# A change to a kernel

A Trainium2 kernel in raw Bass. Each change is traced through the code before it is run; then its result is given, and at the end why.

## The inputs

From the reference program:

~~~python
D_MODEL = 2048
BATCH = 1
SEQ = 256
DEPTH = 1
MEM_LEN = 256
HEAD_DIM = 128
MOBA_HEADS = 8
MOBA_BLOCK = 256
MOBA_TOPK = 3
MOBA_Q_CHUNK = 16
DIL_CONFIGS = ((128, 1), (512, 4), (2048, 16))
DIL_HEADS_PER_GROUP = 4
MEM_HEADS = 4
MEM_HEAD_DIM = 256
ROPE_THETA = 10000.0
RMS_EPS = 1e-6
NEG = -1e30
N_BRANCH = 3
W_A = MOBA_HEADS * HEAD_DIM
W_B_QKV = len(DIL_CONFIGS) * DIL_HEADS_PER_GROUP * HEAD_DIM
W_B_OUT = DIL_HEADS_PER_GROUP * HEAD_DIM
W_M = MEM_HEADS * MEM_HEAD_DIM
IN_SPLITS = (W_A, W_A, W_A, W_A, W_B_QKV, W_B_QKV, W_B_QKV, W_B_OUT, W_M, W_M, N_BRANCH * D_MODEL)
IN_WIDTH = sum(IN_SPLITS)
D_MIX = D_MODEL
D_LRU = D_MIX // 2
D_RET = D_MIX - D_LRU
LRU_BLOCKS = 8
LRU_BLOCK_W = D_LRU // LRU_BLOCKS
CONV_W = 4
LRU_C = 8.0
RET_HEADS = 8
RET_HD = D_RET // RET_HEADS
CHUNK = 128
ROPE_BASE = 10000.0
D_FF = ((8 * D_MODEL + 3 * 256 - 1) // (3 * 256)) * 256
EPS = 1e-6
D_IN = 2 * D_LRU + 4 * D_RET
_drawn_inputs = setup_inputs
def setup_inputs(seed=0):
    out = dict(first_inputs(seed))
    for name, value in second_inputs(seed + 1).items():
        if name != "x":
            out[name + "_2"] = value
    return out
def setup_inputs(seed=0):
    import zlib
    import numpy as np
    out = dict(_drawn_inputs(seed))
    spreads = {}
    factors = {'norm_in_g': 4.155,
     'norm_mem_g': 8.0,
     'ln1_w_2': 2.993,
     'conv_b_2': 9.186,
     'gate_a_b_2': 64.0,
     'gate_x_b_2': 64.0,
     'ret_gn_w_2': 6.805,
     'ln2_w_2': 3.998,
     'final_norm_w_2': 7.622}
    for name, (base, spread) in spreads.items():
        noise = np.random.default_rng([zlib.crc32(name.encode()), seed]).standard_normal(out[name].shape)
        drawn = base * np.exp(spread * noise) if base else spread * noise
        out[name] = __import__('jax').numpy.asarray(drawn.astype(out[name].dtype))
    for name, factor in factors.items():
        out[name] = (out[name] * factor).astype(out[name].dtype)
    return out
~~~

## The kernel

This version passes the check below. Parts that the changes do not touch are left out, as marked.

~~~python
from contextlib import ExitStack
import numpy as np
import concourse.bass as bass
from concourse import mybir
ALU = mybir.AluOpType
ACT = mybir.ActivationFunctionType
F32 = mybir.dt.float32
F32R = mybir.dt.float32r
BF16 = mybir.dt.bfloat16
AX = mybir.AxisListType.X
P = 128
S = 256
NT = S // P
D = 2048
KC = D // P
NW = 512
HD = 128
EPS = 1e-6
SLOTS = 4
KIB = 1024
SBUF0 = 16640
QUAD = NW // HD
# ... lines 23 to 27 left out
class Walk:
# ... lines 29 to 45 left out
    def step(self, *names):
# ... lines 47 to 49 left out
        before = dict(self.n)
# ... lines 51 to 69 left out
def build(nc, x, mem, w_in, w_mkv, w_pa, w_pb, w_pm, w_out, fin1_g, w_in2, w_out2, w_gate, w_up, w_down,
          fin2_g, gate_a, gate_x, vecs, consts_d, decay_d, spill, out):
    ctx = ExitStack()
    with ctx:
        def at(name, shape, dt, kib):
            return nc.alloc_sbuf_tensor_at(name, shape, dt, offset=SBUF0 + int(kib * KIB))
        def sem(name):
            return ctx.enter_context(nc.semaphore(name))
# ... lines 78 to 86 left out
        x_tok = at("x_tok", [P, NT, D], F32, 120)
        mem_tok = at("mem_tok", [P, NT, D], F32, 136)
        qmT = at("qmT", [P, 8, S], F32, 136)
        zmT = at("zmT", [P, 8, S], F32, 144)
# ... lines 91 to 93 left out
        qaT, kaT, va, zaT = (
# ... lines 95 to 99 left out
        zbT = at("zbT", [P, QUAD, S], F32, 156)
# ... lines 101 to 120 left out
        FC = w_down.shape[0] // P
        ffT_lo = at("ffT_lo", [P, FC, S], F32R, 48)
        ffT_hi = at("ffT_hi", [P, FC, S], F32R, 140)
        g_row1 = at("g_row1", [P, D], F32, 176)
# ... lines 125 to 132 stand in the diff
        lru_a, lru_root, lru_y, gelu = (lt_b[:, k] for k in range(4))
        stage = at("stage", [P, NT, NW], F32, 191)
        tmp = at("tmp", [P, NT, NW], F32, 195)
        sq_out = at("sq_out", [P, D], BF16, 195)
# ... lines 137 to 158 left out
        R = {name: dict(r=small[:, 88 + 6 * k:90 + 6 * k], half=small[:, 90 + 6 * k:92 + 6 * k],
# ... lines 160 to 177 left out
        ps = ctx.enter_context(nc.psum_tensor("ps", [P, 8 * NW], F32))
        def bank(b, lo=0, hi=NW):
            return ps[:, b * NW + lo:b * NW + hi]
        raw_in = [sem(f"raw_in{k}") for k in range(SLOTS)]
        hi_ready = sem("hi_ready")
        lo_ready = sem("lo_ready")
        w_used = sem("w_used")
        acc_free = [sem("acc_free0"), sem("acc_free1")]
        z_tanh = sem("z_tanh")
        z_made, b_out, b_in, b_hi, b_used = (sem(n) for n in ("z_made", "b_out", "b_in", "b_hi", "b_used"))
# ... lines 188 to 195 stand in the diff
            sem(n) for n in ("l_sq", "l_arg", "l_conv", "l_gate", "l_own", "l_tanh", "l_nt", "l_sqrt", "l_y", "l_hi", "l_lo"))
        sq_done, n_mean, n_root, r_made = sem("sq_done"), sem("n_mean"), sem("n_root"), sem("r_made")
        h_made, out_scaled, out_made = sem("h_made"), sem("out_scaled"), [sem("out_made0"), sem("out_made1")]
# ... lines 199 to 204 stand in the diff
        spilled, in_h2, stored = sem("spilled"), sem("in_h2"), sem("stored")
        x_added, row_made = sem("x_added"), sem("row_made")
        t0_done, t0_hi, t0_lo = (sem(n) for n in ("t0_done", "t0_hi", "t0_lo"))
        acc_done, rows_added, sums_made, part_made, rows_sq, rows_root, rows_inv, rows_scaled = (
            sem(n) for n in ("acc_done", "rows_added", "sums_made", "part_made", "rows_sq", "rows_root", "rows_inv", "rows_scaled"))
        pool_c, vec_ps, cols_ready, lam_abs, lam_e, lam_ready = (
            sem(n) for n in ("pool_c", "vec_ps", "cols_ready", "lam_abs", "lam_e", "lam_ready"))
        A0, B0 = 0, 4 * 1024
        QB, KB, VB, ZB = B0, B0 + 1536, B0 + 3072, B0 + 4608
        QM, ZM, GT = ZB + 512, ZB + 512 + 1024, ZB + 512 + 2048
        NG = D // NW
        NF = w_gate.shape[1] // NW
        def mem_unit(h):
# ... lines 218 to 240 stand in the diff
            while h >= len(chunks(tiles[i])):
                i, h = i + 1, h - len(chunks(tiles[i]))
            tiles[i].setdefault(key, {}).setdefault(h, []).append(f)
# ... lines 244 to 250 stand in the diff
        def masks(unit, t):
            m = unit["mask"][t]
            tiles = consts[:, C_MASK:C_END].rearrange("p (m c) -> p m c", c=P)
            if m == "dil0":
                return tiles[:, M_DIL + 1:M_DIL + 6:2, :]
            if m == "dil1":
                return tiles[:, M_DIL:M_DIL + 6, :]
            n = len(unit["blocks"][t])
# ... lines 259 to 262 left out
        def tiles_attention():
            out_ = [dict(w=w_in, col=QM + NW * n, x="x", post=("turn", qmT, n * QUAD)) for n in range(2)]
            out_ += [dict(w=w_in, col=ZM + NW * n, x="x", post=("siluT", zmT, n * QUAD)) for n in range(2)]
            for half in range(2):
                c = A0 + half * NW
                four = [dict(w=w_in, col=c, x="x", post=("rope", qaT[half], 0)),
# ... lines 269 to 281 left out
        def tiles_merge(n):
            out_ = [dict(w=w_in, col=n * NW + (GT + b * D), x="x", post=("gate", b)) for b in (2, 0, 1)]
# ... lines 284 to 287 left out
        def tiles_two():
            out_ = []
# ... lines 290 to 311 left out
        def cut_pair(tiles, trip=None):
# ... lines 313 to 318 left out
        def tiles_out():
            one, two = res_tiles(w_out, "m", x1, 0, what="u")
            three, four = res_tiles(w_out, "m", x1, 1, what="u")
# ... lines 322 to 337 left out
        def res_tiles(weight, x, dst, k=0, hcs=HCS, what=""):
            return [dict(w=weight, col=(k * 2 + m) * NW, x=x, hcs=hcs, post=("res", dst, k * 2 + m, what)) for m in range(2)]
        def tiles_out2():
            one, two = res_tiles(w_out2, "y2", h2, 0, what="u2")
            three, four = res_tiles(w_out2, "y2", h2, 1, what="u2")
            one, two, three, four = far(one, None), far(two, 36), far(three, 37), far(four, 38)
# ... lines 344 to 478 left out
        def _(act):
# ... lines 480 to 495 left out
            def tile_squares(prev):
                _, dst, n, what = prev["post"]
                act.wait_ge(sq_done, w.n["sq"])
                to = sq_out if what == "out" else sq_res
# ... lines 500 to 507 left out
            def job_hi(q, hi, factors):
                pair = q % 2
                act.wait_ge(tx_done[pair], w(f"j{pair}", 1))
                for c in range(QUAD):
                    kc = q * QUAD + c
                    ins = nc.scalar.activation(hi[:, kc], bank(4 + 2 * pair, c * S, (c + 1) * S), ACT.Copy,
                                               scale=factors[:, kc:kc + 1])
                ins.then_inc(tx_hi[pair], 1)
                w.step(f"j{pair}", f"h{pair}")
            def unit_exp(unit):
                act.wait_ge(u_max, unit["n"] + 1)
                for t in range(NT):
                    a, n = sb_at(unit, t)
                    src = scores[:, a:a + n] if unit["mask"] else ps[:, unit["s_at"][t]:unit["s_at"][t] + n]
# ... lines 522 to 545 stand in the diff
                nc.scalar.activation(yT_hi[:, kc:kc + n], y_tok[:, 0:n], ACT.Copy, scale=0.5).then_inc(u_hi, 1)
            def ret_hi(n):
                act.wait_ge(r_yT, n + 1)
                nc.scalar.activation(y2T_hi[:, 8 + n], bank(ret_y_bank(n), 0, S), ACT.Copy, scale=gn_half[:, n:n + 1]).then_inc(r_hi, 1)
# ... lines 550 to 555 left out
            def lru_tanh(n):
# ... lines 557 to 561 left out
                nc.scalar.activation(lru_t, bank(7, 0, S), ACT.Tanh, scale=0.5, bias=gab_half[:, n:n + 1]).then_inc(l_own, 1)
# ... lines 563 to 572 left out
            def post(prev, done):
# ... lines 574 to 576 left out
                if kind[0] in ("take", "silu", "siluT", "gate", "ffg"):
                    act.wait_ge(w_used, w("g", SLOTS - done))
                    act.wait_ge(r_made, R[prev["x"]]["n"])
                    dst = gates[:, kind[1]] if kind[0] == "gate" else ff_g if kind[0] == "ffg" else stage if kind[0] == "siluT" else kind[1]
# ... lines 581 to 602 left out
            def use(kind, buf=stage):
                turned = turned_in(buf)
                act.wait_ge(b_in, w.times("b", 64, 1))
                if kind[0] == "res":
                    hi, v = R[kind[3]]["hi"], R[kind[3]]["v"]
                    for c in range(QUAD):
                        kc = kind[2] * QUAD + c
# ... lines 610 to 612 left out
                elif split_job(kind):
                    dst = ffT_hi if kind[0] == "ffu" else mrgT_hi
# ... lines 615 to 623 left out
                unit = tile.get("unit")
# ... lines 625 to 645 left out
            def chain(tiles, prev):
                for n, tile in enumerate(tiles):
                    tile.setdefault("par", n % 2)
                    prev = run(tile, prev if tile.get("follow", True) else None, tile.get("act_hooks", ()))
# ... lines 650 to 655 stand in the diff
            def log_sigmoid_exp():
                nc.scalar.activation(lamb[:, 0], lam, ACT.Abs).then_inc(lam_abs, 1)
                act.wait_ge(lam_abs, 1)
                nc.scalar.activation(lamb[:, 1], lamb[:, 0], ACT.Exp, scale=-1.0).then_inc(lam_e, 1)
            four = tiles_memkv()
            four[0]["act_hooks"] = {1: jobs(memT_hi, V_MEM, 1), 3: jobs(memT_hi, V_MEM, 2), 5: jobs(memT_hi, V_MEM, 3),
                                    6: [mem_in, lambda: square(mem_tok, sumsq_m, 0)], 7: [lambda: square(mem_tok, sumsq_m, 1)]}
            four[1]["act_hooks"] = {7: [lambda: act.wait_ge(b_out, 16),
                                        lambda: squares(x_tok, sumsq_x, lambda t: act.wait_ge(in_x[t], 16 * QUAD))]}
            for n in (2, 3):
# ... lines 666 to 671 stand in the diff
            nc.scalar.activation(mneg_c[:, :], mneg_c[:, :], ACT.Copy, scale=0.5).then_inc(pool_c, 1)
            act.wait_ge(cols_ready, 1)
            act.wait_ge(t0_done, 1)
            for c in range(2):
                ins = nc.scalar.activation(memT_hi[:, c], bank(4, c * S, (c + 1) * S), ACT.Copy, scale=cols[:, V_MEM + c:V_MEM + c + 1])
            ins.then_inc(t0_hi, 1)
            def second_half():
                act.wait_ge(tx_done[0], 1)
                for c in range(2, QUAD):
                    ins = nc.scalar.activation(memT_hi[:, c], bank(4, c * S, (c + 1) * S), ACT.Copy,
                                               scale=cols[:, V_MEM + c:V_MEM + c + 1])
                ins.then_inc(tx_hi[0], 1)
                w.step("j0", "h0")
            four[0]["act_hooks"][0] = [second_half]
            prev = chain(four, None)
            tiles = tiles_attention() + tiles_merge(0)
# ... lines 688 to 700 stand in the diff
            prev = merge_last(NG - 1)
            tiles = tiles_out()
            first_u = tiles[2]
            uses = [lambda tile=tile, k=k: use(tile["post"], far_u[k % 2]) for k, tile in enumerate(tiles[2:6])]
            tail_hooks(tiles[:4], "act_hooks", {15: [lambda: post(first_u, 2)]})
            tiles[4]["act_hooks"] = {2: [lambda: post_job(first_u, False)]}
            tiles[5]["act_hooks"] = {1: [uses[0]], 6: [uses[1]]}
# ... lines 708 to 710 left out
            tail_hooks(tiles[:4], "act_hooks", {3: [uses[2]], 11: [uses[3]], 15: [lambda: post(first_lx, 2)]})
            tiles[5]["act_hooks"] = {1: [lambda: use(first_lx["post"], far_u[0])], 6: [lambda: use(second_lx["post"], far_u[1])]}
            tiles[6]["act_hooks"] = {7: [lambda: act.wait_ge(spilled, 16 * NT)]}
# ... lines 714 to 717 left out
            tiles[6]["act_hooks"] = {3: [lambda: post_job(first_half, False)]}
            tiles[7]["act_hooks"] = {1: [uses[0]], 6: [uses[1]]}
            tail_hooks(tiles[:6], "act_hooks", {7: [lambda: ret_hi(4)], 10: [lambda: ret_hi(5)], 13: [lambda: ret_hi(6)], 14: [lambda: ret_hi(7)],
                                                15: [lambda: post(first_half, 1)]})
# ... lines 722 to 724 left out
            tail_hooks(tiles, "act_hooks", {3: [uses[2]], 11: [uses[3]], 15: [lambda: post(first_gate, 2)]})
# ... lines 726 to 734 left out
                    tiles[0]["act_hooks"] = {12: [first_root]}
# ... lines 736 to 756 left out
        def _(dve):
# ... lines 758 to 788 left out
                nc.vector.tensor_scalar(f["half"], f["r"], 0.5, None, ALU.mult).then_inc(r_made, 1)
            def sum_up(sums):
                link(nc.vector.reduce_sum(sum_ab, sums, AX))
            def job_lo(q, hi, lo, factors):
                pair = q % 2
                dve.wait_ge(tx_hi[pair], w(f"h{pair}", 1))
                for c in range(QUAD):
                    kc = q * QUAD + c
                    ins = nc.vector.scalar_tensor_tensor(lo[:, kc], bank(4 + 2 * pair, c * S, (c + 1) * S), factors[:, kc:kc + 1],
                                                         hi[:, kc].bitcast(F32), ALU.mult, ALU.subtract)
                ins.then_inc(tx_free[pair], 1)
                w.step(f"j{pair}", f"h{pair}")
            def unit_mask(unit):
                dve.wait_ge(u_score, unit["n"] + 1)
                for t in range(NT):
                    a, n = sb_at(unit, t)
                    src = ps[:, unit["s_at"][t]:unit["s_at"][t] + n]
                    if unit["mask"]:
                        link(nc.vector.tensor_tensor(scores[:, a:a + n].rearrange("p (m c) -> p m c", c=P),
                                                     src.rearrange("p (m c) -> p m c", c=P), masks(unit, t), ALU.add))
                        src = scores[:, a:a + n]
                    last = nc.vector.reduce_max(rowmax[:, t:t + 1], src, AX)
                link(last)
                nc.vector.tensor_scalar(negmax, rowmax, -unit["scale"], None, ALU.mult).then_inc(u_max, 1)
            def unit_turn(unit):
                dve.wait_ge(u_exp, unit["n"] + 1)
                link(nc.vector.reciprocal(rinv, rowsum))
                link(nc.vector.tensor_tensor(rinv, rinv, R["x"]["r"], ALU.mult))
                for t in range(NT):
# ... lines 818 to 834 stand in the diff
                n = unit["width"] // P
                nc.vector.tensor_tensor(y_tok[:, 0:n], bank(7, 0, n * S).rearrange("p (c s) -> p c s", s=S), unit["zT"],
                                        ALU.mult).then_inc(u_y, 1)
            def unit_lo(unit):
                dve.wait_ge(u_hi, unit["n"] + 1)
                kc, n = unit["kc"], unit["width"] // P
                nc.vector.scalar_tensor_tensor(yT_lo[:, kc:kc + n], y_tok[:, 0:n], 0.5, yT_hi[:, kc:kc + n].bitcast(F32),
                                               ALU.mult, ALU.subtract).then_inc(u_lo, 1)
            def ret_decay(n):
# ... lines 844 to 847 left out
                nc.vector.tensor_tensor(probsT[:, S:S + P], bank(6, S, S + P), decay[:, n, 0:P], ALU.mult).then_inc(r_dec, 1)
            def ret_norm(n):
# ... lines 850 to 863 left out
                half, h = n // QUAD, n % QUAD
# ... lines 865 to 897 left out
            def rotate(par):
# ... lines 899 to 905 left out
                for a in range(2):
                    last = nc.vector.tensor_tensor(t5[:, :, :, a], a5[:, :, :, 1 - a],
# ... lines 908 to 917 left out
            def post(prev, done, signal=None, turn=True):
# ... lines 919 to 922 left out
                if kind[0] in ("silu", "siluT", "ffg"):
                    dst = kind[1] if kind[0] == "silu" else stage[:, :, :] if kind[0] == "siluT" else ff_g[:, :, :]
# ... lines 925 to 934 left out
                if kind[0] == "turn":
                    for t in range(NT):
                        last = nc.vector.tensor_scalar(stage[:, t], accs[t], R[prev["x"]]["r"][:, t:t + 1], None, ALU.mult)
# ... lines 938 to 988 left out
            def use(kind, buf=stage):
                turned = turned_in(buf)
                if kind[0] == "res":
                    f = R[kind[3]]
                    dve.wait_ge(b_hi, w("bh", 1))
                    for k in range(QUAD):
                        kc = kind[2] * QUAD + k
# ... lines 996 to 1014 left out
                unit = tile.get("unit")
# ... lines 1016 to 1071 left out
            def turn_x(q, g):
                pair = q % 2
                if g == 0:
                    for t in range(NT):
                        dve.wait_ge(in_x[t], 16 * QUAD)
                    dve.wait_ge(tx_free[pair], w(f"j{pair}"))
                rows = x_tok[32 * g:32 * (g + 1), :, q * NW:(q + 1) * NW].rearrange("p t (c m a) -> p t m c a", c=QUAD, m=4)
                to = ps[:, (4 + 2 * pair) * NW:(6 + 2 * pair) * NW].rearrange("p (c t s) -> p t c s", c=QUAD, t=NT)
                for m in range(4):
# ... lines 1081 to 1086 stand in the diff
                factors("mem")
                w.n["sq"] = NT
            def x_factors():
                dve.wait_ge(sq_done, 2 * NT)
# ... lines 1091 to 1111 left out
            nc.vector.tensor_copy(cols[:, 0:V_END], bank(0, 0, V_END)).then_inc(cols_ready, 1)
# ... lines 1113 to 1115 left out
            four = tiles_memkv()
# ... lines 1117 to 1122 left out
            def second_half():
                first_lo(tx_hi[0], range(2, QUAD), tx_free[0])
                w.step("j0", "h0")
            four[0]["dve_hooks"] = {0: [second_half], 1: jobs(memT_hi, memT_lo, V_MEM, 1), 3: jobs(memT_hi, memT_lo, V_MEM, 2),
                                    5: jobs(memT_hi, memT_lo, V_MEM, 3)}
            four[1]["dve_hooks"] = {1: [mem_factors]}
            for n in (2, 3):
                four[n]["dve_hooks"] = {6: jobs(xT_hi, xT_lo, V_IN, 2 * n - 4), 7: jobs(xT_hi, xT_lo, V_IN, 2 * n - 3)}
# ... lines 1131 to 1148 stand in the diff
            prev = merge_last(NG - 1)
            tiles = tiles_out()
            first_u = tiles[2]
            uses = [lambda tile=tile, k=k: use(tile["post"], far_u[k % 2]) for k, tile in enumerate(tiles[2:6])]
# ... lines 1153 to 1155 left out
            tail_hooks(tiles[:4], "dve_hooks", {
                14: [lambda: dve.wait_ge(in_res, 16 * NT), lambda: dve.wait_ge(in_g1, 16)],
                15: [lambda: post(first_u, 2, turn=False)]})
            tiles[4]["dve_hooks"] = {0: [turn_first_u], 3: [lambda: post_job(first_u, False)]}
            tiles[5]["dve_hooks"] = {1: [uses[0]], 6: [uses[1]]}
# ... lines 1161 to 1163 left out
            tail_hooks(tiles[:4], "dve_hooks", {
                3: [uses[2]], 7: [u_factors], 9: [lambda: second_input(0)], 11: [uses[3]], 13: [lambda: second_input(1)],
                15: [lambda: post(first_lx, 2, turn=False)]})
            tiles[4]["dve_hooks"] = {0: [turn_blocks]}
            tiles[5]["dve_hooks"] = {1: [lambda: use(first_lx["post"], far_u[0])], 6: [lambda: use(second_lx["post"], far_u[1])]}
# ... lines 1169 to 1172 left out
            tiles[6]["dve_hooks"] = {1: [lambda: turn_rows(h2, slice(0, NW))], 3: [lambda: post_job(first_half, False)]}
            tiles[7]["dve_hooks"] = {1: [uses[0]], 6: [uses[1]]}
            tail_hooks(tiles[:6], "dve_hooks", {
                3: [lambda: ret_decay(4)], 5: [lambda: ret_norm(4)],
                7: [lambda: ret_decay(5), lambda: ret_lo(4)], 8: [lambda: ret_norm(5)],
                10: [lambda: ret_decay(6), lambda: ret_lo(5)], 11: [lambda: ret_norm(6)],
                13: [lambda: ret_decay(7), lambda: ret_lo(6)], 14: [lambda: ret_norm(7), lambda: ret_lo(7), lambda: dve.wait_ge(in_h2, 16 * NT * NG)],
                15: [lambda: post(first_half, 1, turn=False)]})
# ... lines 1181 to 1183 left out
            tail_hooks(tiles, "dve_hooks", {3: [uses[2]], 11: [uses[3]], 7: [lambda: last_factors("u2", 4)],
                                           15: [lambda: post(first_gate, 2), lambda: dve.wait_ge(acc_free[0], w("a0"))]})
# ... lines 1186 to 1214 left out
        def _(pe):
# ... lines 1216 to 1223 left out
            def job(q, src, arrived):
                pair = q % 2
                for s in arrived:
                    pe.wait_ge(s, 16 if src is mem_tok else 16 * QUAD)
                if w.n[f"j{pair}"]:
                    pe.wait_ge(tx_free[pair], w(f"j{pair}"))
                transposes(lambda t, c: src[:, t, (q * QUAD + c) * P:(q * QUAD + c + 1) * P], (4 + 2 * pair) * NW, QUAD)\
                    .then_inc(tx_done[pair], 1)
                w.step(f"j{pair}", f"h{pair}")
            def parts_ready(q):
                pe.wait_ge(tx_free[q % 2], quads[q])
            quads = {}
            def unit_scores(unit):
                pe.wait_ge(b_used, unit["turned"])
                pe.wait_ge(tx_free[0], w.n["j0"])
                pe.wait_ge(tx_free[1], w.n["j1"])
                for t in range(NT):
                    o = unit["s_at"][t]
                    blocks = unit["blocks"][t]
                    kts = 1 + max(kt for _, kt in blocks)
                    for qs, ks, _ in [src for src, kt in blocks if kt == 0]:
                        for n, ((qT, qc), (kT, kc)) in enumerate(zip(qs, ks)):
                            ins = nc.tensor.matmul(ps[:, o:o + kts * P], qT[:, qc, t * P:(t + 1) * P], kT[:, kc, 0:kts * P],
                                                   start=n == 0, stop=n == len(qs) - 1)
# ... lines 1248 to 1261 stand in the diff
                if n:
                    pe.wait_ge(r_dec, n)
                pe.wait_ge(tx_free[0], w.n["j0"])
                pe.wait_ge(tx_free[1], w.n["j1"])
                half, h = n // QUAD, n % QUAD
                pe.wait_ge(b_used, (33, 35)[half])
                q, k = qrT[half], krT[half]
                nc.tensor.matmul(bank(6, 0, S), k[:, h, 0:P], q[:, h, 0:S], start=True, stop=True)
                nc.tensor.matmul(bank(6, S, S + P), k[:, h, P:S], q[:, h, P:S], start=True, stop=True).then_inc(r_score, 1)
            def ret_values(n):
# ... lines 1272 to 1276 left out
                half, h = n // QUAD, n % QUAD
# ... lines 1278 to 1280 left out
                nc.tensor.matmul(bank(7, HD, 2 * HD), probsT[:, S:S + P], v[1], start=False, stop=True).then_inc(r_out, 1)
# ... lines 1282 to 1303 left out
            def run(tile, prev):
                par, hcs, per, k0 = tile["par"], tile.get("hcs", HCS), tile.get("per", 2), tile.get("k0", 0)
                hi, lo = PARTS[tile["x"]]
                unit, need, hooks = tile.get("unit"), tile.get("need", {}), tile.get("pe_hooks", {})
# ... lines 1308 to 1310 left out
                for i, h in enumerate(chunks(tile)[:hcs - by_rows]):
# ... lines 1312 to 1317 left out
                    for k in range(per):
                        kc = h * per + k
                        first, last = kc == 0, kc == hcs * per - 1
# ... lines 1321 to 1341 left out
                if by_rows:
                    def rest(t, some, a, b):
                        for c in some:
# ... lines 1345 to 1347 left out
                            for k in range(per):
                                kc = (hcs - SLOTS + c) * per + k
                                last = kc == hcs * per - 1
# ... lines 1351 to 1384 left out
            def begin(tile, src, in_):
# ... lines 1386 to 1388 left out
                transposes(lambda t, c: src[:, t, c * P:(c + 1) * P], 4 * NW, 2).then_inc(t0_done, 1)
                transposes(lambda t, c: src[:, t, (2 + c) * P:(3 + c) * P], 5 * NW, 2).then_inc(tx_done[0], 1)
# ... lines 1391 to 1393 left out
                tile["pe_hooks"] = {2 * q - 3: [lambda q=q: job(q, src, [in_[q]])] for q in (2, 3)}
# ... lines 1395 to 1399 left out
            nc.tensor.transpose(bank(0, P, V_END), vec_b[0:V_END - P, :], ident[0:V_END - P, 0:V_END - P]).then_inc(vec_ps, 1)
            warm(6)
            four = tiles_memkv()
            begin(four[0], mem_tok, in_mem)
            four[0]["need"][0].append(lambda: pe.wait_ge(cols_ready, 1))
            four[2]["pe_hooks"] = {k: [lambda q=q: job(q, x_tok, in_x)] for k, q in ((2, 0), (4, 1))}
            four[3]["pe_hooks"] = {4: [lambda: w.step("j0", "h0", "j1", "h1")]}
            prev = chain(four, None)
            tiles = tiles_attention() + tiles_merge(0)
            tiles[0]["need"] = {0: [lambda: pe.wait_ge(tx_free[0], w.n["j0"] - 1), lambda: pe.wait_ge(tx_free[1], w.n["j1"] - 1)],
                                4: [lambda: pe.wait_ge(tx_free[0], w.n["j0"])],
                                6: [lambda: pe.wait_ge(tx_free[1], w.n["j1"])]}
            for k, units in ((3, 4), (4, 12), (5, 16)):
# ... lines 1413 to 1419 stand in the diff
            prev = merge_last(NG - 1)
            tiles = tiles_out()
            tiles[0]["need"] = {0: [lambda: pe.wait_ge(b_used, 22)]}
            tiles[2]["need"] = {6: [lambda: pe.wait_ge(b_used, 23)]}
            first_u = tiles[2]
            tail_hooks(tiles[:4], "pe_hooks", {15: [lambda: post(first_u)]})
# ... lines 1426 to 1430 left out
            tail_hooks(tiles[:4], "pe_hooks", {15: [lambda: post(first_lx)]})
# ... lines 1432 to 1437 left out
            tail_hooks(tiles[:6], "pe_hooks", {
                0: [lambda: ret_scores(4)], 1: [lambda: ret_values(4)],
                3: [lambda: ret_y(4), lambda: ret_scores(5)], 4: [lambda: ret_values(5)],
                6: [lambda: ret_y(5), lambda: ret_scores(6)], 7: [lambda: ret_values(6)],
                9: [lambda: ret_y(6), lambda: ret_scores(7)], 10: [lambda: ret_values(7)], 12: [lambda: ret_y(7)],
                15: [lambda: post(first_half)]})
# ... lines 1444 to 1448 left out
            tail_hooks(tiles, "pe_hooks", {15: [lambda: post(first_gate)]})
# ... lines 1450 to 1458 left out
def shape_tables():
    f32 = np.float32
    half = HD // 2
# ... lines 1462 to 1485 left out
def kernel(**inputs):
# ... lines 1487 to 1490 left out
    def give(name, a):
        arrays[name] = a
        args.append(nc.dram_tensor(name, a.shape, mybir.dt.from_np(a.dtype), kind="ExternalInput").ap())
# ... lines 1494 to 1502 left out
    args.append(nc.dram_tensor("h_spill", (S, D), F32, kind="Internal").ap())
    args.append(nc.dram_tensor("out_dram", (S, D), F32, kind="ExternalOutput").ap())
# ... lines 1505 to 1507 left out
~~~

## The check

Each version is built for the chip and then run in the instruction-level simulator with its race detector on. The run must end, and the outputs must be finite and agree with the reference within bounds. A version can fail by a data race, a semaphore race, a deadlock, NaN or inf, wrong values, a read of memory that it has not written, or a refusal by the build. The simulator fills memory that was never written with NaN and refuses most reads of bytes that still belong to an earlier tile. The race detector takes semaphore waits and drains, with what follows from them, as order. Queue order serves between TensorE's matmuls and transposes, except in the row-tile case below; on another engine it does not order a compute instruction's write after an earlier compute instruction's read, whatever the distance. It also counts as data races, when nothing orders them, two engines on one PSUM bank and 32-partition quadrant, reads included; two matmuls from different row tiles of one tiling mode into one bank and quadrant; and two Pool instructions in which different Q7 cores both read or both write the same 16 partitions, the cores being counted from each operand's start partition. A wait on an engine's compute instruction covers its earlier compute instructions. Most reads of SBUF or PSUM bytes last written under another tensor's name are refused, padding included.

## Change 1, to the kernel above

~~~diff
--- before.py
+++ after.py
@@ -125,8 +125,10 @@
         g_row2 = at("g_row2", [P, D], F32, 108)
         scores = at("scores", [P, 1152], F32, 176)
         probsT = at("probsT", [P, 1152], F32, 180.5)
+        turned = at("turned", [P, 576], F32, 172)
         consts = at("consts", [P, C_END], F32, 185)
         ident = consts[:, C_ID:C_ID + P]
+        x_blocks = at("x_blocks", [P, NT, NW], F32, 176)
         lt_a = at("lt_a", [P, 4, S], F32, 176)
         lt_b = at("lt_b", [P, 4, S], F32, 187)
         lru_u, lru_t, lru_i, lru_r = (lt_a[:, k] for k in range(4))
@@ -188,8 +190,8 @@
         tx_done = [sem("tx_done0"), sem("tx_done1")]
         tx_hi = [sem("tx_hi0"), sem("tx_hi1")]
         tx_free = [sem("tx_free0"), sem("tx_free1")]
-        u_score, u_max, u_exp, u_turned, u_probs, u_out, u_y, u_hi, u_lo = (
-            sem(n) for n in ("u_score", "u_max", "u_exp", "u_turned", "u_probs", "u_out", "u_y", "u_hi", "u_lo"))
+        u_score, u_max, u_exp, u_turned, u_moved, u_placed, u_out, u_y, u_hi, u_lo = (
+            sem(n) for n in ("u_score", "u_max", "u_exp", "u_turned", "u_moved", "u_placed", "u_out", "u_y", "u_hi", "u_lo"))
         r_score, r_dec, r_out, r_var, r_rstd, r_y, r_yT, r_hi, r_lo = (
             sem(n) for n in ("r_score", "r_dec", "r_out", "r_var", "r_rstd", "r_y", "r_yT", "r_hi", "r_lo"))
         l_sq, l_arg, l_conv, l_gate, l_own, l_tanh, l_nt, l_sqrt, l_y, l_hi, l_lo = (
@@ -199,6 +201,7 @@
         dve_link = sem("dve_link")
         in_mem = [sem(f"in_mem{q}") for q in range(QUAD)]
         in_tables = sem("in_tables")
+        x_turned = sem("x_turned")
         in_x = [sem("in_x0"), sem("in_x1")]
         in_const, in_vec, in_res, in_g1, in_dec, in_gw, in_g2 = (
             sem(n) for n in ("in_const", "in_vec", "in_res", "in_g1", "in_dec", "in_gw", "in_g2"))
@@ -218,23 +221,25 @@
             src = ([(qmT, 2 * h + c) for c in range(2)], [(mkT, 2 * h + c) for c in range(2)],
                    lambda kt: mv[:, kt, h * 256:(h + 1) * 256])
             return dict(n=h, turned=4, z_turned=5 + h // 2, scale=256 ** -0.5, blocks=[[(src, 0), (src, 1)]] * 2, mask=None,
-                        width=256, s_at=(6 * NW, 6 * NW + 256), values=[(src, 0, 0, 0, S), (src, 1, S, 0, S)],
-                        zT=zmT[:, 2 * h:2 * h + 2], kc=12 + 2 * h, whole=(0, 4), copied="p (k t c) -> p t k c")
+                        width=256, s_at=(6 * NW, 6 * NW + 256), values=[(src, 0, (0, 3, 2), 0, S), (src, 1, (1, 4, 2), 0, S)],
+                        zT=zmT[:, 2 * h:2 * h + 2], kc=12 + 2 * h, by_dve=16)
         def moba_unit(n):
             half, h = n // QUAD, n % QUAD
             src = ([(qaT[half], h)], [(kaT[half], h)], lambda kt: va[half][:, kt, h * HD:(h + 1) * HD])
             return dict(n=QUAD + n, turned=(8, 11)[half], z_turned=(9, 12)[half], scale=HD ** -0.5,
                         blocks=[[(src, 0)], [(src, 0), (src, 1)]], width=HD, mask=(M_CAUSAL, M_NONE),
-                        s_at=(6 * NW, 6 * NW + P), values=[(src, 0, 0, 0, S), (src, 1, S, P, S)],
-                        zT=zaT[half][:, h:h + 1], kc=n, whole=(0, 3), copied=None)
+                        s_at=(6 * NW, 6 * NW + P), values=[(src, 0, (0, 2, 1), 0, S), (src, 1, (2, 3, 1), P, S)],
+                        zT=zaT[half][:, h:h + 1], kc=n, by_dve=16)
         def dil_unit(j):
             srcs = [([(qbT, g * QUAD + j)], [(kbT, g * QUAD + j)],
                      lambda kt, g=g: vb[:, g, kt, j * HD:(j + 1) * HD]) for g in range(3)]
             return dict(n=3 * QUAD + j, turned=18, z_turned=19, scale=HD ** -0.5,
                         blocks=[[(s, 0) for s in srcs], [(s, kt) for s in srcs for kt in range(2)]],
                         width=HD, mask=("dil0", "dil1"), s_at=(4 * NW, 5 * NW),
-                        values=[v for g, s in enumerate(srcs) for v in ((s, 0, 3 * P * g, 0, S), (s, 1, 3 * P * g + S, P, S))],
-                        zT=zbT[:, j:j + 1], kc=8 + j, whole=None, copied=None)
+                        values=[v for g, s in enumerate(srcs)
+                                for v in ((s, 0, (g, 4 + 2 * g, 3 + g), 0, S), (s, 1, (4 + 2 * g, 5 + 2 * g, 1), P, S))],
+                        zT=zbT[:, j:j + 1], kc=8 + j, by_dve=8)
+        PIECES = {16: (0, 5, 11, 16), 8: (0, 4, 8)}
         def n_blocks(unit):
             return sum(len(b) for b in unit["blocks"])
         def place(tiles, key, i, h, f):
@@ -244,7 +249,7 @@
         def units_in_tiles():
             out_ = [(4 + n, 0, mem_unit(n)) for n in range(4)]
             out_ += [(8 + n, 0, moba_unit(n)) for n in range(8)]
-            return out_ + [(21 + n, 4, dil_unit(n)) for n in range(4)]
+            return out_ + [(21 + n, 2, dil_unit(n)) for n in range(4)]
         def sb_at(unit, t):
             w0 = P * len(unit["blocks"][0])
             return (0, w0)[t], P * len(unit["blocks"][t])
@@ -522,24 +527,19 @@
                     ins = nc.scalar.activation(scores[:, a:a + n], src, ACT.Exp, bias=negmax[:, t:t + 1],
                                                scale=unit["scale"], accum_out=rowsum[:, t:t + 1])
                 ins.then_inc(u_exp, 1)
-            def unit_probs(unit, first, last):
+            def unit_move(unit, first, last):
                 n = n_blocks(unit)
-                turned = probsT[:, 0:n * P].rearrange("p (m b a) -> p m b a", m=4, a=32)
-                to = scores[:, 0:n * P].rearrange(unit["copied"], t=NT, c=P) if unit["copied"] else \
-                    scores[:, 0:n * P].rearrange("p (b c) -> p b c", c=P)
-                if first == 0:
-                    act.wait_ge(u_turned, unit["n"] + 1)
+                if first == unit["by_dve"]:
+                    act.wait_ge(u_turned, unit["n"] + 1 - 3 * QUAD)
+                    act.wait_ge(u_out, unit["n"])
+                to = probsT[:, 0:n * P].rearrange("p (b c) -> p b c", c=P)
+                blocks = turned[:, 0:n * S // 4].rearrange("p (m b a) -> p m b a", m=2, a=32)
                 for k in range(first, last):
                     m, g = k // 4, k % 4
-                    src = turned[32 * g:32 * (g + 1), m]
-                    if unit["copied"]:
-                        src = src.rearrange("p (t k) a -> p t k a", t=NT)
-                        dst = to[32 * m:32 * (m + 1), :, :, 32 * g:32 * (g + 1)]
-                    else:
-                        dst = to[32 * m:32 * (m + 1), :, 32 * g:32 * (g + 1)]
-                    ins = nc.scalar.activation(dst, src, ACT.Copy)
+                    ins = nc.scalar.activation(to[32 * m:32 * (m + 1), :, 32 * g:32 * (g + 1)],
+                                               blocks[32 * g:32 * (g + 1), m - 2], ACT.Copy)
                 if last == 16:
-                    ins.then_inc(u_probs, 1)
+                    ins.then_inc(u_moved, 1)
             def unit_hi(unit):
                 act.wait_ge(u_y, unit["n"] + 1)
                 kc, n = unit["kc"], unit["width"] // P
@@ -650,6 +650,19 @@
                 return prev
             def jobs(hi, v, *quads):
                 return [lambda q=q: job_hi(q, hi, cols[:, v:v + KC]) for q in quads]
+            def move_x(q, first, last):
+                pair = q % 2
+                if first == 0:
+                    act.wait_ge(x_turned, 1)
+                    act.wait_ge(tx_free[pair], w(f"j{pair}"))
+                to = ps[:, (4 + 2 * pair) * NW:(6 + 2 * pair) * NW].rearrange("p (c t s) -> p t c s", c=QUAD, t=NT)
+                blocks = x_blocks[:, :, :].rearrange("p t (m c a) -> p m t c a", m=4, c=QUAD)
+                for k in range(first, last):
+                    m, g = k // 4, k % 4
+                    ins = nc.scalar.activation(to[32 * m:32 * (m + 1), :, :, 32 * g:32 * (g + 1)],
+                                               blocks[32 * g:32 * (g + 1), m], ACT.Copy)
+                if last == 16:
+                    ins.then_inc(tx_done[pair], 1)
             def mem_in():
                 for q in range(QUAD):
                     act.wait_ge(in_mem[q], 16)
@@ -666,6 +679,8 @@
                 four[n]["act_hooks"] = {6: jobs(xT_hi, V_IN, 2 * n - 4), 7: jobs(xT_hi, V_IN, 2 * n - 3)}
             last = four[3]["act_hooks"].pop(7)
             four[3]["act_hooks"][5] = [log_sigmoid_exp]
+            for h, a, b in ((0, 0, 3), (1, 3, 6), (2, 6, 9), (4, 9, 12), (5, 12, 13), (7, 13, 16)):
+                four[3]["act_hooks"].setdefault(h, []).append(lambda a=a, b=b: move_x(3, a, b))
             act.dma_start(vec_a[:, :], vecs[0:P]).then_inc(in_vec, 16)
             act.dma_start(vec_b[0:V_END - P, :], vecs[P:V_END]).then_inc(in_vec, 16)
             act.wait_ge(pool_c, 1)
@@ -688,13 +703,10 @@
             tiles[0]["act_hooks"] = {1: last}
             for i, o, unit in units_in_tiles():
                 place(tiles, "act_hooks", i, o + 4, lambda unit=unit: unit_exp(unit))
-                if unit["whole"]:
-                    cuts, at_ = (0, 6, 11, 16), o + 7
-                else:
-                    cuts, at_ = (0, 4, 8, 12, 16), o + 6
-                for k, (a, b) in enumerate(zip(cuts, cuts[1:])):
-                    place(tiles, "act_hooks", i, at_ + k, lambda unit=unit, a=a, b=b: unit_probs(unit, a, b))
-                place(tiles, "act_hooks", i, o + (13 if unit["whole"] else 12), lambda unit=unit: unit_hi(unit))
+                if unit["by_dve"] == 8:
+                    place(tiles, "act_hooks", i, o + 6, lambda unit=unit: unit_move(unit, 8, 12))
+                    place(tiles, "act_hooks", i, o + 7, lambda unit=unit: unit_move(unit, 12, 16))
+                place(tiles, "act_hooks", i, o + 13, lambda unit=unit: unit_hi(unit))
             prev = chain(tiles, prev)
             for i in range(NG - 1):
                 chain(tiles_merge(i + 1), merge_last(i))
@@ -818,17 +830,22 @@
                     a, n = sb_at(unit, t)
                     ins = nc.vector.tensor_scalar(scores[:, a:a + n], scores[:, a:a + n], rinv[:, t:t + 1], None, ALU.mult)
                 link(ins)
+                if unit["by_dve"] == 8:
+                    n = n_blocks(unit)
+                    nc.vector.transpose(turned[:, 0:n * S // 4],
+                                        scores[:, 0:n * P].rearrange("p (b m a) -> p m b a", m=4, a=32)[:, 2:4]).then_inc(u_turned, 1)
+            def unit_place(unit, first, last):
+                if first == 0 and unit["n"]:
+                    dve.wait_ge(u_out, unit["n"])
                 n = n_blocks(unit)
-                if unit["whole"]:
-                    ins = nc.vector.transpose(probsT[:, 0:n * P], scores[:, 0:n * P].rearrange("p (b m a) -> p m b a", m=4, a=32))
-                else:
-                    to = probsT[:, 0:n * P].rearrange("p (m b a) -> p m b a", m=4, a=32)
-                    a, size = sb_at(unit, 1)
-                    late_rows = scores[:, a:a + size].rearrange("p (g k m a) -> p g m k a", k=2, m=4, a=32)
-                    nc.vector.transpose(to[:, :, 0:n:3], scores[:, 0:a].rearrange("p (g m a) -> p m g a", m=4, a=32))
-                    for g in range(3):
-                        ins = nc.vector.transpose(to[:, :, 3 * g + 1:3 * g + 3], late_rows[:, g])
-                ins.then_inc(u_turned, 1)
+                to = probsT[:, 0:n * P].rearrange("p (b c) -> p b c", c=P)
+                rows = scores[:, 0:n * P].rearrange("p (b c) -> p b c", c=P)
+                for k in range(first, last):
+                    m, g = k // 4, k % 4
+                    ins = nc.vector.transpose(to[32 * m:32 * (m + 1), :, 32 * g:32 * (g + 1)],
+                                              rows[32 * g:32 * (g + 1), :, 32 * m:32 * (m + 1)])
+                if last == unit["by_dve"]:
+                    ins.then_inc(u_placed, 1)
             def unit_y(unit):
                 dve.wait_ge(b_used, unit["z_turned"])
                 dve.wait_ge(u_out, unit["n"] + 1)
@@ -1081,6 +1098,12 @@
                     ins = nc.vector.transpose(to[32 * m:32 * (m + 1), :, :, 32 * g:32 * (g + 1)], rows[:, :, m])
                 if g == 3:
                     ins.then_inc(tx_done[pair], 1)
+            def block_x(q):
+                for t in range(NT):
+                    dve.wait_ge(in_x[t], 16 * QUAD)
+                for t in range(NT):
+                    ins = nc.vector.transpose(x_blocks[:, t], x_tok[:, t, q * NW:(q + 1) * NW].rearrange("p (c m a) -> p m c a", c=QUAD, m=4))
+                ins.then_inc(x_turned, 1)
             def mem_factors():
                 dve.wait_ge(sq_done, NT)
                 root(sumsq_m, 0)
@@ -1131,18 +1154,21 @@
             last = four[3]["dve_hooks"].pop(7)
             four[2]["dve_hooks"][1] = [x_factors]
             four[2]["dve_hooks"][7].append(lambda: turn_x(2, 0))
-            for h in range(7):
-                four[3]["dve_hooks"][h] = [lambda h=h: turn_x(2 + (h + 1) // 4, (h + 1) % 4)] + four[3]["dve_hooks"].get(h, [])
+            four[2]["dve_hooks"][5] = [lambda: block_x(3)]
+            for h, g in ((1, 1), (2, 2), (4, 3)):
+                four[3]["dve_hooks"][h] = [lambda g=g: turn_x(2, g)]
             first_lo(t0_hi, range(2), t0_lo)
             prev = chain(four, None)
             tiles = tiles_attention() + tiles_merge(0)
             tiles[0]["dve_hooks"] = {1: last, 6: [log_sigmoid]}
             for i, o, unit in units_in_tiles():
-                whole = bool(unit["whole"])
                 place(tiles, "dve_hooks", i, o + 4, lambda unit=unit: unit_mask(unit))
-                place(tiles, "dve_hooks", i, o + (6 if whole else 5), lambda unit=unit: unit_turn(unit))
-                place(tiles, "dve_hooks", i, o + (12 if whole else 11), lambda unit=unit: unit_y(unit))
-                place(tiles, "dve_hooks", i, o + (13 if whole else 12), lambda unit=unit: unit_lo(unit))
+                place(tiles, "dve_hooks", i, o + 5, lambda unit=unit: unit_turn(unit))
+                cuts = PIECES[unit["by_dve"]]
+                for k, (a, b) in enumerate(zip(cuts, cuts[1:])):
+                    place(tiles, "dve_hooks", i, o + 6 + k, lambda unit=unit, a=a, b=b: unit_place(unit, a, b))
+                place(tiles, "dve_hooks", i, o + 13, lambda unit=unit: unit_y(unit))
+                place(tiles, "dve_hooks", i, o + 14, lambda unit=unit: unit_lo(unit))
             prev = chain(tiles, prev)
             for i in range(NG - 1):
                 chain(tiles_merge(i + 1), merge_last(i))
@@ -1248,14 +1274,17 @@
                         o += kts * P
                 ins.then_inc(u_score, 1)
             def unit_values(unit):
-                pe.wait_ge(u_probs, unit["n"] + 1)
+                pe.wait_ge(u_placed, unit["n"] + 1)
                 if unit["n"]:
                     pe.wait_ge(u_y, unit["n"])
                 if unit["n"] == 3 * QUAD:
                     pe.wait_ge(acc_free[1], w("a1"))
+                if unit["by_dve"] == 8:
+                    pe.wait_ge(u_moved, unit["n"] + 1 - 3 * QUAD)
+                held = probsT[:, 0:n_blocks(unit) * P].rearrange("p (b c) -> p b c", c=P)
                 for d in range(unit["width"] // P):
-                    for n, ((_, _, v), kt, p0, a, b) in enumerate(unit["values"]):
-                        ins = nc.tensor.matmul(bank(7, d * S + a, d * S + b), v(kt)[:, d * P:(d + 1) * P], scores[:, p0:p0 + b - a],
+                    for n, ((_, _, v), kt, (first, end, step), a, b) in enumerate(unit["values"]):
+                        ins = nc.tensor.matmul(bank(7, d * S + a, d * S + b), v(kt)[:, d * P:(d + 1) * P], held[:, first:end:step],
                                                start=n == 0, stop=n == len(unit["values"]) - 1)
                 ins.then_inc(u_out, 1)
             def ret_scores(n):
@@ -1413,7 +1442,7 @@
                 tiles[22 + k]["need"] = {0: [lambda units=units: pe.wait_ge(u_lo, units)]}
             for i, o, unit in units_in_tiles():
                 place(tiles, "pe_hooks", i, o, lambda unit=unit: unit_scores(unit))
-                place(tiles, "pe_hooks", i, o + 7, lambda unit=unit: unit_values(unit))
+                place(tiles, "pe_hooks", i, o + (8 if unit["n"] < 3 * QUAD else 9), lambda unit=unit: unit_values(unit))
             prev = chain(tiles, prev)
             for i in range(NG - 1):
                 chain(tiles_merge(i + 1), merge_last(i))
~~~

### Trace

1. Hunks in order.
 - New `turned` at 172 KiB (576 fp32, 2304 bytes) and `x_blocks` at 176 KiB (4 KiB, over `scores` and `lt_a`).
 - `u_probs` goes; `u_moved`, `u_placed` and `x_turned` arrive.
 - `values` become (first, end, step) block ranges; `by_dve` and `PIECES` are added; the dilated units start at offset 2 instead of 4.
 - ACT: `unit_probs` becomes `unit_move`; new `move_x` writes PSUM banks 6 and 7.
 - DVE: `unit_turn` fills `turned` for dilated units; new `unit_place` writes `probsT`; new `block_x`; hooks move.
 - PE: `unit_values` reads `probsT`, at offset 8 or 9.

2. Are the x transposes right? `block_x(3)` reads x_tok as (m c a) blocks, so x_blocks[32g+a, t, m, c, p] = x_tok[32g+p, t, c, m, a]. `move_x` copies `blocks[32g.., m]`, shape [32,2,4,32], to `to[32m.., :, :, 32g..]`, also [32,2,4,32], with columns (c t s). That yields token 32g+p at feature 32m+a. Pieces 0-3, 3-6, 6-9, 9-12, 12-13, 13-16 cover 16 copies once each. The outputs are fp32 in PSUM from ScalarE, which the Trainium skill's PSUM page allows.

3. Who orders banks 6 and 7? At tile four[3], chunk 0, ACT has stepped j1 three times (mem q1, mem q3, x q1), so it waits `tx_free[1]` for three DVE `job_lo` runs. Each followed `tx_hi`, so ACT's own reads and PE's transposes are also behind it. `turn_x(2, g)` uses banks 4 and 5 on DVE, which are disjoint. `tx_done[1]` gets its fourth increment from ACT, after ACT itself waited for three. `job_hi(3)`, in tiles[0] chunk 1, waits for four. `turn_x(3, ·)` is gone from DVE, so no double increment arises. For q=2, g=0 stays at four[2] chunk 7, g=1,2,3 run at chunks 1, 2, 4, and the job is at 6.

4. Does ACT block on something behind it? x_turned comes from DVE at four[2] chunk 5; `tx_free[1]` at 3 comes from DVE at four[2] chunk 7, which needs only ACT at that same chunk. No cycle.

5. Is x_blocks overwritten while ACT reads it? The first write of `scores` is unit 0's `unit_exp` on ACT. Queue order is not enough. It waits u_max, from u_score, and `unit_scores` waits `tx_free[1]` at its full count, which follows ACT's wait on its own `move_x` increment. Closed. Every byte of x_blocks is written under its name before the read.

6. Block ranges. Memory unit: t0 has blocks 0,1 and t1 has 2,3; (0,3,2) gives 0,2 and (1,4,2) gives 1,3, each 256 columns. Moba: (0,2,1) gives 0,1 and (2,3,1) gives 2 for columns P..S. Dilated: kt 0 sits at g and 3+2g; (g, 4+2g, 3+g) gives exactly those (0,3; 1,5; 2,7), and kt 1 sits at 4+2g, so 4, 6, 8. All agree with n=3, 4 or 9. The rhs is [P,2,128] against a flat 256-column output; the free sizes match, and how the builder compares the shapes is not printed.

7. Placement. For k=(m,g), `rows[32g.., :, 32m..]` transposed into `to[32m.., :, 32g..]` gives key 32m+a, query 32g+p. Pieces 0-5-11-16 or 0-4-8 cover the DVE share; ACT's 8..15 write partitions 64..127 and DVE's 0..7 write 0..63. `turned` holds m=2,3, 2·9·32 = 576, read with `m - 2`. It fits exactly.

8. Waits around probsT. DVE's first piece waits `u_out >= n`; ACT's first waits the same and `u_turned >= n-11`. PE waits `u_placed >= n+1` and, for dilated units, `u_moved >= n-11`. u_turned and u_moved are incremented only for dilated units, once each. RAW on scores: `link(ins)` precedes both the transpose into `turned` and `unit_place`. Refilling `turned` for unit 13 follows u_exp of 13, an ACT instruction after ACT's moves of 12, so that is covered.

9. Order of units on PE. Tiles have 8 chunks here. Memory and moba: values(n) land at tile i+1, chunk 0, where scores(n+1) also sit; unit n is placed first, so values(n) is first. Dilated: scores(13) is at tile 22 chunk 2, values(12) at offset 11, tile 22 chunk 3. The order is now reversed, so values(12)'s waits no longer stand before scores(13).

10. Can scores(13) overwrite banks 4..6 while DVE's mask(12) reads them? mask(12) is at tile 21 chunk 6. Before chunk 2 of tile 22 PE has consumed chunks split by DVE, with `lo_ready` waits on later DVE instructions, which cover earlier ones. The wait itself is in omitted lines, but the split weights need it. The race closes on that.

11. Can mask(13), tile 22 chunk 6, overwrite `scores` while DVE's place(12) at chunks 0 and 1 still reads? It waits u_score 14. If hooks precede chunk work, PE's chunk 1 wait covers place at chunk 1; if they follow it, PE's chunk 2 wait does. In a mixed case the four slots make chunk 6 wait for PE's use of chunk 2. Each way leads through a DVE completion after the place. For moba, PE's u_placed wait precedes scores(n+1), closing it directly.

12. y_tok. y(13), tile 23 chunk 7, waits u_out 14, hence u_placed 14, whose last piece at tile 23 chunk 1 is after lo(12) at chunk 0. lo(12) waited u_hi, so ACT's read is also finished. y and hi share an offset of 13; mask and exp already share offset 4 with DVE feeding ACT, and jobs share one with ACT feeding DVE, so both directions are possible at one index.

13. Deadlock. PE at offset 8 waits for DVE at offset 8, and DVE there needs PE's use four chunks back. Dilated: PE at 11 waits for pieces at relative 9. Unit 15: if tiles 25 and 26 have four chunks, y and hi fall at tile 26 chunk 3, lo at offset 16, tile 27 chunk 0, where `u_lo >= 16` is needed; that was 4+12 before too. DVE reaches that chunk with PE at tile 26.

14. Is b_used 18 available for scores(12), now two chunks earlier at tile 21 chunk 2? Six turned q/k tiles among ten tiles 12..21; the tile order is left out. With v last, the last turned tile is 18 or earlier and its use falls before tile 21. Only a turned tile at 20 could matter.

15. Space and owners. `turned` ends at 174.25 KiB, below `scores`; zbT ends at 160 KiB. The owners of 160..176 are in omitted lines. The later `ffT_hi` and `g_row1` overlap, but they follow the last unit's u_out chain. x_blocks ends at 180 KiB, below consts.

16. Weighing. Indices, counts and transposed layouts all agree. The riskiest new access is scores(13) into banks 4..6 ahead of values(12), closed by PE's waits on later DVE splits. What remains is the unseen owner of 172 KiB and the tile order. The forecast is a pass.

Verdict before the run: it passes the check (chance of passing: 77 in 100).

### Result

The version passed the check. It also gave the right result on a Trainium2 chip.

## Why change 1 passed

A near version failed with a data race:

~~~text
RaceCondition: Single-core race (core 0)
WRITE(scores_104) without proper synchronization with prior op READ(scores_104) which is PE instruction #2671, but this WRITE is only synchronized with PE instructions through #2658.
Prior Instruction I-10695 :  PE Matmult wait:S[acc_free1]>=12 out=[dt.float32@ps_set+3584:[[4096, 128], [1, 256]]] in=[dt.float32@scores_104_set:[[1152, 128], [1, 256]], dt.float32@vb_74_set:[[3072, 128], [1, 128]]] start_tensor_calc=True stop_tensor_calc=False tile_size=(128, 128) tile_position=(0, 0) 
[cut]
~~~

From that version to this one (the hunks that bear on the fault; 7 others are left out):

~~~diff
--- before.py
+++ after.py
@@ -247,10 +250,8 @@
             out_ = [(4 + n, 0, mem_unit(n)) for n in range(4)]
             out_ += [(8 + n, 0, moba_unit(n)) for n in range(8)]
-            return out_ + [(21 + n, n, dil_unit(n)) for n in range(4)]
-        def base(unit):
-            return 576 * (unit["n"] % 2) if unit["whole"] else 0
+            return out_ + [(21 + n, 2, dil_unit(n)) for n in range(4)]
         def sb_at(unit, t):
             w0 = P * len(unit["blocks"][0])
-            return base(unit) + (0, w0)[t], P * len(unit["blocks"][t])
+            return (0, w0)[t], P * len(unit["blocks"][t])
         def masks(unit, t):
             m = unit["mask"][t]
@@ -527,23 +528,17 @@
                                                scale=unit["scale"], accum_out=rowsum[:, t:t + 1])
                 ins.then_inc(u_exp, 1)
-            def unit_probs(unit, first, last):
+            def unit_move(unit, first, last):
                 n = n_blocks(unit)
-                turned = probsT[:, 0:n * P].rearrange("p (m b a) -> p m b a", m=4, a=32)
-                o = base(unit)
-                to = scores[:, o:o + n * P].rearrange(unit["copied"], t=NT, c=P) if unit["copied"] else \
-                    scores[:, o:o + n * P].rearrange("p (b c) -> p b c", c=P)
-                if first == 0:
-                    act.wait_ge(u_turned, unit["n"] + 1)
+                if first == unit["by_dve"]:
+                    act.wait_ge(u_turned, unit["n"] + 1 - 3 * QUAD)
+                    act.wait_ge(u_out, unit["n"])
+                to = probsT[:, 0:n * P].rearrange("p (b c) -> p b c", c=P)
+                blocks = turned[:, 0:n * S // 4].rearrange("p (m b a) -> p m b a", m=2, a=32)
                 for k in range(first, last):
                     m, g = k // 4, k % 4
-                    src = turned[32 * g:32 * (g + 1), m]
-                    if unit["copied"]:
-                        src = src.rearrange("p (t k) a -> p t k a", t=NT)
-                        dst = to[32 * m:32 * (m + 1), :, :, 32 * g:32 * (g + 1)]
-                    else:
-                        dst = to[32 * m:32 * (m + 1), :, 32 * g:32 * (g + 1)]
-                    ins = nc.scalar.activation(dst, src, ACT.Copy)
+                    ins = nc.scalar.activation(to[32 * m:32 * (m + 1), :, 32 * g:32 * (g + 1)],
+                                               blocks[32 * g:32 * (g + 1), m - 2], ACT.Copy)
                 if last == 16:
-                    ins.then_inc(u_probs, 1)
+                    ins.then_inc(u_moved, 1)
             def unit_hi(unit):
                 act.wait_ge(u_y, unit["n"] + 1)
@@ -839,16 +831,20 @@
                     ins = nc.vector.tensor_scalar(scores[:, a:a + n], scores[:, a:a + n], rinv[:, t:t + 1], None, ALU.mult)
                 link(ins)
+                if unit["by_dve"] == 8:
+                    n = n_blocks(unit)
+                    nc.vector.transpose(turned[:, 0:n * S // 4],
+                                        scores[:, 0:n * P].rearrange("p (b m a) -> p m b a", m=4, a=32)[:, 2:4]).then_inc(u_turned, 1)
+            def unit_place(unit, first, last):
+                if first == 0 and unit["n"]:
+                    dve.wait_ge(u_out, unit["n"])
                 n = n_blocks(unit)
-                if unit["whole"]:
-                    o = base(unit)
-                    ins = nc.vector.transpose(probsT[:, 0:n * P], scores[:, o:o + n * P].rearrange("p (b m a) -> p m b a", m=4, a=32))
-                else:
-                    to = probsT[:, 0:n * P].rearrange("p (m b a) -> p m b a", m=4, a=32)
-                    a, size = sb_at(unit, 1)
-                    late_rows = scores[:, a:a + size].rearrange("p (g k m a) -> p g m k a", k=2, m=4, a=32)
-                    nc.vector.transpose(to[:, :, 0:n:3], scores[:, 0:a].rearrange("p (g m a) -> p m g a", m=4, a=32))
-                    for g in range(3):
-                        ins = nc.vector.transpose(to[:, :, 3 * g + 1:3 * g + 3], late_rows[:, g])
-                ins.then_inc(u_turned, 1)
+                to = probsT[:, 0:n * P].rearrange("p (b c) -> p b c", c=P)
+                rows = scores[:, 0:n * P].rearrange("p (b c) -> p b c", c=P)
+                for k in range(first, last):
+                    m, g = k // 4, k % 4
+                    ins = nc.vector.transpose(to[32 * m:32 * (m + 1), :, 32 * g:32 * (g + 1)],
+                                              rows[32 * g:32 * (g + 1), :, 32 * m:32 * (m + 1)])
+                if last == unit["by_dve"]:
+                    ins.then_inc(u_placed, 1)
             def unit_y(unit):
                 dve.wait_ge(b_used, unit["z_turned"])
@@ -1277,12 +1275,15 @@
                 ins.then_inc(u_score, 1)
             def unit_values(unit):
-                pe.wait_ge(u_probs, unit["n"] + 1)
+                pe.wait_ge(u_placed, unit["n"] + 1)
                 if unit["n"]:
                     pe.wait_ge(u_y, unit["n"])
                 if unit["n"] == 3 * QUAD:
                     pe.wait_ge(acc_free[1], w("a1"))
+                if unit["by_dve"] == 8:
+                    pe.wait_ge(u_moved, unit["n"] + 1 - 3 * QUAD)
+                held = probsT[:, 0:n_blocks(unit) * P].rearrange("p (b c) -> p b c", c=P)
                 for d in range(unit["width"] // P):
-                    for n, ((_, _, v), kt, p0, a, b) in enumerate(unit["values"]):
-                        ins = nc.tensor.matmul(bank(7, d * S + a, d * S + b), v(kt)[:, d * P:(d + 1) * P], scores[:, base(unit) + p0:base(unit) + p0 + b - a],
+                    for n, ((_, _, v), kt, (first, end, step), a, b) in enumerate(unit["values"]):
+                        ins = nc.tensor.matmul(bank(7, d * S + a, d * S + b), v(kt)[:, d * P:(d + 1) * P], held[:, first:end:step],
                                                start=n == 0, stop=n == len(unit["values"]) - 1)
                 ins.then_inc(u_out, 1)
@@ -1442,5 +1443,5 @@
             for i, o, unit in units_in_tiles():
                 place(tiles, "pe_hooks", i, o, lambda unit=unit: unit_scores(unit))
-                place(tiles, "pe_hooks", i, o + (9 if unit["whole"] else 10), lambda unit=unit: unit_values(unit))
+                place(tiles, "pe_hooks", i, o + (8 if unit["n"] < 3 * QUAD else 9), lambda unit=unit: unit_values(unit))
             prev = chain(tiles, prev)
             for i in range(NG - 1):
~~~

The fragile point is the dilated hand-over. `scores(13)` runs at tile 22 chunk 2 and `unit_values(12)` at tile 22 chunk 3 (2 + 9 = 11), so `u_score` at 14 says nothing about `values(12)`. That is harmless because PE no longer reads `scores`. It reads `held`, a view of `probsT`, and both later writers wait first: `dve.wait_ge(u_out, unit["n"])` in `unit_place` and `act.wait_ge(u_out, unit["n"])` in `unit_move`.

The near version had the same inversion: `scores(13)` at tile 22 chunk 1, `values(12)` at chunk 2 (0 + 10), with PE reading `scores[:, base(unit) + p0:...]` and `base` 0 for dilated units. The named read #2671 waits `acc_free1`, outputs at 3584 = 7·512 and reads `vb`, so it is the first matmul of `values(12)`. The writer is not named; likely it is `unit_mask(13)`, whose `u_score` wait covers PE only through `scores(13)`, plausibly #2658.

The kernel before the change also read `scores`, but ran `values(12)` at chunk 3 and `scores(13)` at chunk 4, so `u_score` covered the read. The rule, from the check and the message: a wait covers an engine's instructions only up to the one waited on.

The trace in hindsight. The forecast was right. Step 8 decides it, with `u_out >= n` before each refill of `probsT` by either engine; step 9 found the reversed order, in which the score semaphore does not cover `values(12)`. Steps 10 and 11 rested on left-out `lo_ready` waits and hook order, step 13 on unprinted slot waits, step 14 on the left-out tile order and step 15 on unseen owners of 160 to 176 KiB. The pass settles for the simulator that banks 4 to 6, the `scores` refill, `b_used` 18 and the space at 172 KiB hold. Step 16 ranked `scores(13)` into banks 4 to 6 as riskiest, while the near version's failure was on PE's operand read.

To carry over. When pipeline offsets put the next unit's score matmuls ahead of this unit's value matmuls, check that whatever overwrites the value matmuls' operand waits, directly or through other engines, on their own completion (`u_out`) or on that of a later PE matmul, not only on the score semaphore.
